# A change to a kernel

A Trainium2 kernel in Tile. Each change is traced through the code before it is run; then its result is given, and at the end why.

## The inputs

From the reference program:

~~~python
D_MODEL = 1024
BATCH = 1
SEQ = 512
DEPTH = 2
DEC_BATCH = 1
DEC_SEQ = 64
PAST_LEN = 1024
CHUNK = 64
EPS = 1e-6
GLA_HEADS = 4
GLA_KEY_DIM = D_MODEL // 2
GLA_VALUE_DIM = D_MODEL
GLA_DK = GLA_KEY_DIM // GLA_HEADS
GLA_DV = GLA_VALUE_DIM // GLA_HEADS
GLA_GATE_RANK = 16
GLA_GATE_NORM = 16.0
SSD_INNER = 2 * D_MODEL
SSD_HEADDIM = 64
SSD_HEADS = SSD_INNER // SSD_HEADDIM
SSD_GROUPS = 4
SSD_DSTATE = 128
CONV_WIDTH = 4
SSD_CONV_DIM = SSD_INNER + 2 * SSD_GROUPS * SSD_DSTATE
N_BRANCH = 2
IN_SPLITS = (GLA_KEY_DIM, GLA_KEY_DIM, GLA_VALUE_DIM, GLA_VALUE_DIM, GLA_GATE_RANK,
             SSD_INNER, SSD_CONV_DIM, SSD_HEADS, N_BRANCH * D_MODEL)
D_IN_PROJ = sum(IN_SPLITS)
PEER_HEADS = 8
PEER_NKEYS = 128
PEER_EXPERTS = PEER_NKEYS * PEER_NKEYS
PEER_DQ = 256
PEER_TOPK = 16
PEER_TOKEN_BLOCK = 128
kernel_name = "hybrid_gla_ssd_peer_streaming_step"
~~~

The reference program's inputs, by name, type and shape:

~~~text
x_prompt: float32 [1, 512, 1024]
x_sample: float32 [1, 64, 1024]
state_gla: float32 [2, 1, 4, 128, 256]
state_ssd: float32 [2, 1, 32, 64, 128]
state_conv: float32 [2, 1, 3, 3072]
c_prompt: float32 [1, 1024]
c_sample: float32 [1, 1024]
w_ada: float32 [2, 1024, 6144]
b_ada: float32 [2, 6144]
norm1_w: float32 [2, 1024]
w_in: float32 [2, 1024, 10288]
gla_gk_w2: float32 [2, 16, 512]
gla_gk_b: float32 [2, 512]
gla_norm_w: float32 [2, 256]
gla_proj: float32 [2, 1024, 1024]
ssd_conv_w: float32 [2, 4, 3072]
ssd_conv_b: float32 [2, 3072]
ssd_dt_bias: float32 [2, 32]
ssd_A_log: float32 [2, 32]
ssd_D: float32 [2, 32]
ssd_norm_w: float32 [2, 2048]
ssd_proj: float32 [2, 2048, 1024]
w_out: float32 [2, 1024, 1024]
norm2_w: float32 [2, 1024]
peer_wq: float32 [2, 1024, 2048]
peer_keys1: float32 [2, 8, 128, 128]
peer_keys2: float32 [2, 8, 128, 128]
peer_u: float32 [2, 16384, 1024]
peer_v: float32 [2, 16384, 1024]
final_norm_w: float32 [1024]
~~~

## The kernel

This version passes the check below. Parts that the changes do not touch are left out, as marked.

~~~python
import math
from contextlib import ExitStack
from itertools import islice
import concourse.bass as bass
import concourse.tile as tile
from concourse import mybir
from concourse._compat import with_exitstack
F32 = mybir.dt.float32
F32R = mybir.dt.float32r
I32 = mybir.dt.int32
U32 = mybir.dt.uint32
AF = mybir.ActivationFunctionType
ALU = mybir.AluOpType
PSUM = bass.MemoryType.PSUM
DRAM = bass.MemoryType.DRAM
P = 128
L = 2
D = 1024
KB = 8
NS = 64
NP = 512
T = NS + NP
HT = T // 2
EPS = 1e-6
TILES = [(0, NS)] + [(NS + P * i, P) for i in range(NP // P)]
NBLK = 128
EB = 128
GX = 32
GR = P // GX
GT = P + GX
TD = T - GT
QTILES = [(T - P, P)] + [(P * i, min(P, T - P - P * i)) for i in range((T - P + P - 1) // P)]
TG = 52
NG = TD // TG
GB = 8
LW = 4
UY = 6 * TD * 0.453e-3
# ... lines 38 to 48 stand in the diff
NC_ = 50
NF1, NF2 = 3, 3
FL, MA, MP = 1, 3, 2
AB = 2
MC = 1
SD = 1
GQ = 16
S1 = 58
R_GD = 0.38
R_GLA = 0.26
R_GN = 0.67
R_N0 = 0.9
R_N1 = 0.4
R_ADA = 0.44
SM = {}
_off = 0
for _n, _w in (("b_ada", 48), ("n1w", 8), ("n2w", 8), ("convw", 96), ("convb", 24), ("gkb", 4),
               ("gnw", 2), ("snw", 16), ("Dc", 16), ("prev", 72), ("fw", 8)):
    SM[_n] = (_off, _off + _w)
    _off += _w
NSM = _off
class Weights:
    def __init__(self, nc, raw, parts, raw_bufs, lead):
        self.nc, self.raw, self.parts = nc, raw, parts
        self.items, self.rt, self.sp = [], {}, {}
        self.nd = self.ns = 0
        self.rb, self.lead = raw_bufs, lead
        self.stop = 1 << 30
        self.dve = set()
        self.extra, self.nl = None, -1
        self.narrow = 1 << 30
    def widen(self, pool):
        self.extra, self.nl = pool, -1
        self.rb = 5 if pool else 3
    def add(self, aps, pool=None, tag="w"):
        for a in aps:
            self.items.append((a, self.parts if pool is None else pool, tag))
        return len(self.items) - len(aps)
    @staticmethod
    def width(a):
        return math.prod(a.shape[1:])
    def _load(self, i):
        a = self.items[i][0]
        self.nl += 1
        src = self.raw if self.extra is None or i >= self.narrow or self.nl % 5 < 3 else self.extra
        r = src.tile([P, self.width(a)], F32, name=f"raw{i}", tag="raw")
        self.nc.sync.dma_start(r if len(a.shape) == 2 else r.rearrange("p (b c) -> p b c", b=a.shape[1]), a)
        self.rt[i] = r
    def _split(self, i):
        a, pool, tag = self.items[i]
        pool = pool if pool is self.parts else pool[0]
        w = self.width(a)
        r = self.rt.pop(i)
# ... lines 102 to 106 left out
    def advance(self, upto):
        while self.ns < min(upto, self.stop, len(self.items)):
            while self.nd <= self.ns:
# ... lines 110 to 113 left out
        while self.nd < min(self.ns + (3 if self.nd >= self.narrow else self.rb), len(self.items)):
            self._load(self.nd)
            self.nd += 1
    def preload(self, upto):
        while self.nd < upto:
            self._load(self.nd)
            self.nd += 1
    def get(self, i):
        self.advance(i + 1 + self.lead)
        return self.sp.pop(i)
class Slots:
    def __init__(self, *tiles):
        self.free = list(tiles)
    def tile(self, shape, dtype, name=None, tag=None):
        return self.free.pop(0)[:, :shape[-1]]
def weave(main, *sides, drain=True):
    st = [[g, r, 0.0, True] for g, r in sides]
    for _ in main:
        for s in st:
            s[2] += s[1]
            while s[3] and s[2] >= 1.0:
                s[2] -= 1.0
                s[3] = next(s[0], None) is not None
# ... lines 137 to 140 left out
def pace(main, side):
    a = b = 0.0
    for t in main:
        a += t
        while b <= a:
            t = next(side, None)
# ... lines 147 to 155 left out
def hybrid_kernel(ctx, tc, A, O):
    nc = tc.nc
    PE, DV, AC, PO = nc.tensor, nc.vector, nc.scalar, nc.gpsimd
    ctx.enter_context(tc.manual_schedule())
    pool = lambda name, bufs=1, **k: ctx.enter_context(tc.tile_pool(name=name, bufs=bufs, **k))
    cst = pool("cst")
    hp = pool("hp")
# ... lines 163 to 167 left out
    def open_pairs(i):
        st = ExitStack()
        pairs[:] = [st, st.enter_context(tc.tile_pool(name=f"pp{i}", bufs=2, space=PSUM))]
# ... lines 171 to 193 left out
    fold = cst.tile([P, GX], F32, name="fold")
# ... lines 195 to 197 left out
    g_dram = [dram.tile([NG, P, (P + 16) * TG], F32, name=f"g_dram{l}") for l in range(L)]
    a_dram = [dram.tile([AH, P, TD], F32, name=f"a_dram{l}") for l in range(L)]
# ... lines 200 to 215 left out
    class SumSq:
# ... lines 217 to 220 left out
        def square(self, blk):
            sq = self.tp.tile([P, T], F32, name=f"{self.name}q{self.i}", tag=self.tag, bufs=self.bufs)
            AC.activation(sq, blk, AF.Square)
            self.pend.append(sq)
        def more(self, blk, eng=PO):
# ... lines 226 to 228 left out
        def block(self, b, blk):
            if b in (0, 6, 7):
                self.square(blk)
            else:
                self.more(blk, DV)
        def mm(self, keep=0):
            while len(self.pend) > keep:
                sq = self.pend.pop(0)
# ... lines 237 to 243 left out
    def modulate(x, r, sc, sh, name, t_, each):
        hi = hp.tile([P, KB, T], F32R, name=name + "hi", tag="hhi")
        lo = hp.tile([P, KB, T], F32R, name=name + "lo", tag="hlo")
# ... lines 247 to 259 left out
    def fan(blocks):
        def step(i, k, xh, xl):
            (hi, lo), mc, ps = blocks[i]
            ws = slice(k * mc, (k + 1) * mc)
            for j, (w, xx) in enumerate(((hi, xh), (hi, xl), (lo, xh))):
# ... lines 265 to 283 left out
    def cond_setup():
        c = cst.tile([P, KB, 2], F32, name="adac")
        nc.scalar.dma_start(c, A["cT"].rearrange("p (k s) -> p k s", s=2))
        for l in range(L):
            s_ = cst.tile([P, NSM], F32, name=f"sm{l}")
            nc.scalar.dma_start(s_, A["small"][l])
            sm.append(s_)
            mods.append(cst.tile([P, 48, 2], F32, name=f"mod{l}"))
# ... lines 292 to 297 left out
        silc.append(cp)
# ... lines 299 to 301 left out
    def ada_gen(tp, chunks, bufs):
# ... lines 303 to 315 left out
        for i, (l, n, kq) in enumerate(todo):
# ... lines 317 to 338 left out
            for c0, nm in ((2, "n1w"), (8, "n2w")):
                if n in (c0, c0 + 1):
                    o = 4 * (n - c0)
# ... lines 342 to 347 left out
    def mixer(l, x, r):
# ... lines 349 to 358 left out
        with tc.tile_pool(name=f"nm{l}", bufs=1) as tp:
            if x is None:
# ... lines 361 to 364 left out
                next(ada)
# ... lines 366 to 373 left out
                r = rstd_of(tp, sums, D, EPS, "x0")
# ... lines 375 to 379 left out
            alts[l][0].append(Slots(*(tp.tile([P, D], F32R, name=f"alt{l}_{i}") for i in range(2 * (NF1 - 2)))))
            W.stop = base + NF1
            pj = []
            for i in range(NF1):
                mc = 64 if i == 0 else P
                ps = pair(f"f{l}_{i}") if i == 2 else [pat(f"f{l}_{i}_{a}") for a in range(2)]
                pj.append((nxt(), mc, ps))
            t_ = tp.tile([P, KB, T], F32, name=f"nt{l}")
            hh, hl = modulate(x, r, sc1, sh1, f"n1_{l}", t_, fan(pj))
# ... lines 389 to 392 left out
        def proj(evac, src=None, nk=KB, mcols=P):
            xh, xl = src or (hh, hl)
            hi, lo = nxt()
            ps = ppt(f"pj{l}_{cur[0]}")
            for k in range(nk):
                ws = slice(k * mcols, (k + 1) * mcols)
                for j, (w, xx) in enumerate(((hi, xh), (hi, xl), (lo, xh))):
# ... lines 400 to 406 left out
        mst = ExitStack()
        bg = mst.enter_context(tc.tile_pool(name=f"bg{l}", bufs=1))
        def big(name, slot):
            return bg.tile([P, KB, T], F32, name=f"{name}{l}", tag=f"big{slot}")
        pfp = mst.enter_context(tc.tile_pool(name=f"pf{l}", bufs=2))
        sst = ExitStack()
        sg = sst.enter_context(tc.tile_pool(name=f"sg{l}", bufs=1))
        wk = sst.enter_context(tc.tile_pool(name=f"wk{l}", bufs=2))
# ... lines 415 to 433 left out
        for c0, n in TILES:
            DV.memset(rst[:, c0:c0 + 1], 0.0)
        att_sb = []
        for i in range(2):
            t_ = sg.tile([P, 4, P], F32, name=f"att{i}")
            PO.memset(t_, 0.0)
            att_sb.append(t_)
# ... lines 441 to 444 left out
        def gd_gen():
# ... lines 446 to 480 left out
            for t, (c0, n) in enumerate(TILES):
                pt = pat(f"dtp{l}_{t}")
                PE.transpose(pt[:n, 0:32], xx[:, c0:c0 + n], ident[o_, 32:64])
                PE.transpose(pt[:n, 32:64], dl[:, c0:c0 + n], ident[o_, 32:64])
# ... lines 485 to 489 left out
            for t, (c0, n) in enumerate(TILES):
# ... lines 491 to 497 left out
        vt = big("v", 1)[:, 0:8, :].rearrange("p k t -> p (k t)")[:, 0:4 * D].rearrange("p (t c) -> p t c", t=4)
        vs = sg.tile([NS, D], F32, name="vs", tag="Ss")
# ... lines 500 to 502 left out
        def v_evac(ps, b):
            f = pfp.tile([P, T], F32, name=f"vf{b}", tag="pf")
            AC.activation(halves(f), ps[:, :, :HT], AF.Copy)
            pend.append((b, f))
        def v_tr():
            while pend:
                b, f = pend.pop()
                pt, pu = pat(f"vp{l}_{b}"), pat(f"vu{l}_{b}")
                PE.transpose(pu[:NS, :P], f[:, 0:NS], ident)
                for t in range(4):
                    c0 = TILES[t + 1][0]
                    PE.transpose(pt[:, t * P:(t + 1) * P], f[:, c0:c0 + P], ident)
                DV.tensor_copy(vt[:, :, b * P:(b + 1) * P], pt.rearrange("p (t c) -> p t c", t=4))
                DV.tensor_copy(vs[:, b * P:(b + 1) * P], pu[:NS, :P])
        def qkv_gen():
# ... lines 518 to 520 left out
            for b in range(8):
                for i, _ in enumerate(proj(lambda ps: v_evac(ps, b))):
# ... lines 523 to 526 left out
        def conv(ps, cb, dst):
# ... lines 528 to 552 left out
            cq.extend([lambda: (tap(0), tap(1)), lambda: tap(2), act, fin])
        cq = []
        def staged(it):
            while True:
                if cq:
                    cq.pop(0)()
                if next(it, None) is None:
# ... lines 560 to 566 left out
        def gla_gen():
# ... lines 568 to 570 left out
            def prep(t):
                c0, n = TILES[t]
                cs = slice(c0, c0 + n)
                bs = bp[:, :, cs]
                mid, last = c0 + n // 2 - 1, c0 + n - 1
                qkt = hp.tile([P, 2, 4, P], F32, name=f"gqk{t}", tag="h2t")
                qik = wk.tile([P, 2, 4, P], F32, name=f"gqi{t}", tag="xw")
                def ex(src, sc, j):
                    e = wk.tile([P, 4, P], F32, name=f"ge{t}_{j}", tag="wt")[:, :, :n]
                    AC.activation(e, src, AF.Exp, scale=sc)
# ... lines 581 to 594 left out
            def scores(t):
# ... lines 596 to 598 left out
                qkt, qik, dec = pr.pop(t)
                at = pat(f"gat{l}_{t}").rearrange("p (h i) -> p h i", h=4)
# ... lines 601 to 615 left out
            for t, (c0, n) in enumerate(TILES):
                scores(t + 1)
                yield 1
                cs = slice(c0, c0 + n)
                zero = t == 1
                asb, kn, qik, dec = at_.pop(t)
                v = vtile(t)
                os_ = []
                for hb in range(2):
# ... lines 625 to 632 left out
                    os_.append(o)
# ... lines 634 to 651 left out
        def gla_norm():
            for h in range(4):
# ... lines 654 to 656 left out
                ss.more(qk[:, 2 * h + 1, :])
# ... lines 658 to 666 left out
        def ssd_gen(hf, xs, bc):
# ... lines 668 to 681 left out
            def mk_ab(t, g):
                if t < len(TILES) and t != 1:
# ... lines 684 to 687 left out
                    abq.append(ab)
            def prep(t):
                c0, n = TILES[t]
                cs = slice(c0, c0 + n)
                xd = hp.tile([P, 16, 64], F32, name=f"xd{t}", tag="h2t")
# ... lines 693 to 718 left out
            for t, (c0, n) in enumerate(TILES):
                cs = slice(c0, c0 + n)
                zero = t == 1
                xd, xw, bt, cbm, mb = pr.pop(t)
# ... lines 723 to 734 left out
                def intra(q, yi):
                    wt = wts.pop(q)
# ... lines 737 to 741 left out
                def inter(g):
                    ab = abq.pop(0)
# ... lines 744 to 816 left out
        gq = gate_gen(qk)
        weave(chain(conv_gen(1, xs1, bc1), islice(gq, GQ)), (ssd_gen(0, xs0, bc0), (31 + SD) / (46 + GQ)),
              (gla_norm(), R_GN))
        weave(chain(gq, gate_gen(xs0)), (ssd_gen(1, xs1, bc1), (31 + SD) / (S1 - GQ)))
        nc.sync.dma_start(O["conv"][l], cvo.rearrange("p a b c -> p (a b c)"))
        sst.close()
        mg = mst.enter_context(tc.tile_pool(name=f"mg{l}", bufs=1))
# ... lines 824 to 833 left out
        def norm_gen(xs, hf):
            for g in range(2):
                ss = SumSq(mg, 1, f"sn{l}_{hf}{g}", "ssq")
                for b in range(4):
                    (ss.more if b else ss.square)(xs[:, 4 * g + b, :])
# ... lines 839 to 851 left out
        if l == 0:
            ada = ada_gen(mg, [(0, n) for n in range(4, 12)] + [(1, n) for n in range(12)], 6)
            next(ada)
            side = [(ada, R_ADA)]
        weave(gate_gen(xs1), (chain(split_gen(oT, qk), norm_gen(xs0, 0)), R_N0))
        def sig_gen(src, out):
            for b in range(8):
# ... lines 859 to 863 left out
                yield from proj(lambda ps: out(b, th[0], ps), src)
# ... lines 865 to 889 left out
        ss = SumSq(mg, 3, f"n2s{l}", "ssq")
        def x_out(ps, b):
            for a, c, s in ((0, slice(0, NS), 0), (0, slice(NS, HT), 1), (1, slice(HT, T), 1)):
                pc = slice(c.start - a * HT, c.stop - a * HT)
                DV.scalar_tensor_tensor(x[:, b, c], ps[:, a, pc], ga1[:, b, s:s + 1], x[:, b, c],
                                        op0=ALU.mult, op1=ALU.add)
            if b >= 6:
                ss.mm()
            ss.block(b, x[:, b, :])
        for b in range(8):
            for _ in proj(lambda ps: x_out(ps, b), mT):
                pass
        nc.scalar.dma_start(xs_dram, x)
        spare = mg.tile([P, KB, T], F32R, name="spare", tag="phi")
        nt = mg.tile([P, KB, T], F32, name="n2t", tag="plo")
        sums = ss.sums()
        for g, _ in side:
            for _ in g:
                pass
        r = rstd_of(mg, sums, D, EPS, f"n2r{l}")
        alts[l][1].append(Slots(*(spare.rearrange("p k t -> p (k t)")[:, i * D:(i + 1) * D]
                               for i in range(2 * (NF2 - 2)))))
        W.stop = cur[0] + NF2
        pq = []
        for i in range(NF2):
            ps = pair(f"fq{l}_{i}") if i < 2 else [pat(f"fq{l}_{i}_{a}") for a in range(2)]
            pq.append((nxt(), P, ps))
        h2 = modulate(x, r, m[:, 32:40, :], m[:, 24:32, :], f"n2_{l}", nt, fan(pq))
        W.stop = 1 << 30
        W.advance(cur[0] + 1)
        mst.close()
        return h2, nxt, [q_[2] for q_ in pq]
    def v_plan():
        sums = [(1, 0, GB // 2)]
        for c in range(0, EB, GB):
            sums += [(0, c, c + GB), (1, c + GB // 2, min(c + GB // 2 + GB, EB))]
        return [(h, c, c == c0, c + 2 == c1) for h, c0, c1 in sums for c in range(c0, c1, 2)]
    def peer(l, h2, nxt, pq):
        hh, hl = h2
        m = mods[l]
        vpl = [None]
        plan = v_plan()
        ub, vb = {}, {}
        for i in range(AH):
            ub[i] = W.add([A["uT"][l, i]])
        for i, (h, c, _, _) in enumerate(plan):
            if AH <= i + LW < EB:
                ub[i + LW] = W.add([A["uT"][l, i + LW]])
            vb[i] = W.add([A["v"][l, c:c + 2, :, h * QF * P:(h + 1) * QF * P].rearrange("b e c -> e b c")],
                          *((vpl, "v") if i >= VF else ()))
            if VF < i < EB - LW and i % 4 < (2 if AH <= i + LW else 1):
                W.dve.add(vb[i])
# ... lines 942 to 947 stand in the diff
        gidx = hp.tile([P, P], I32, name=f"gidx{l}", tag="gidx")
        gw = hp.tile([P, P], F32, name=f"gw{l}", tag="gw")
        gidx2 = hp.tile([P, GX], I32, name=f"gidx2{l}", tag="gidx2")
        gw2 = hp.tile([P, GX], F32, name=f"gw2{l}", tag="gw2")
        def u_mm(b):
            hi, lo = W.get(ub[b])
            ps = pat(f"u{l}_{b}")
            ups[b] = ps
            for k in range(KB):
                ws = slice(k * P, (k + 1) * P)
                for j, (w, x) in enumerate(((hi, hh), (hi, hl), (lo, hh))):
                    PE.matmul(ps[:, :TD], w[:, ws], x[:, k, :TD], start=k == 0 and j == 0, stop=k == KB - 1 and j == 2)
                if k % 2 == 1 and k < KB - 1:
                    yield UY
        ups = {}
        def u_gen(b):
            yield from u_mm(b)
            ps = ups.pop(b)
            a = up.tile([P, TD], F32, name=f"ag{b}", tag="ag", bufs=3)
            AC.activation(a, ps[:, :TD], AF.Gelu)
            nc.scalar.dma_start(a_dram[l][b], a)
            yield UY
        def tokens(parts):
# ... lines 971 to 993 stand in the diff
                return lambda j, g: DV.scalar_tensor_tensor(g, g, 1.0, hold, op0=ALU.mult, op1=ALU.mult,
                                                            accum_out=a[:, j:j + 1])
            def vadd(w):
                def use(j, g):
                    if j == 0:
                        DV.tensor_scalar(hold, g, w[:, 0:1], None, op0=ALU.mult)
                    else:
                        DV.scalar_tensor_tensor(hold, g, w[:, j:j + 1], hold, op0=ALU.mult, op1=ALU.add)
                return use
            def weigh(w, a):
# ... lines 1004 to 1012 stand in the diff
                    PE.matmul(hold[:, k * GX:(k + 1) * GX], keep["g"][:, k * P:(k + 1) * P], fold, start=True, stop=True)
            def add_x():
# ... lines 1015 to 1020 stand in the diff
            def add():
                for k in range(KB):
                    DV.scalar_tensor_tensor(acc[:, k, T - P:T], hold[:, k * P:(k + 1) * P], ga2[:, k, 1:2],
# ... lines 1024 to 1045 stand in the diff
        nc.scalar.dma_start(keys, A["keys"][l])
        NQ = len(QTILES)
        s = t1.tile([P, NQ, 16, P], F32, name="s")
        v = t1.tile([P, NQ, 16, 16], F32, name="tv")
        ix = t1.tile([P, NQ, 16, 16], U32, name="tix")
        ixf = t1.tile([P, NQ, 8, 2, 16], F32, name="tixf")
        for ti, (c0, n) in enumerate(QTILES):
            if n < P:
                PO.memset(v[n:, ti], 0.0)
                PO.memset(ixf[n:, ti], 0.0)
        sc_q, tk_q = [], []
        def wq_evac(ps, b):
            qT = t1.tile([P, T], F32, name=f"qT{b}", tag="qT", bufs=3)
            for a in range(2):
                AC.activation(qT[:, H2[a]], ps[a][:, :HT], AF.Copy)
            sc_q.append((b, qT))
        def scores():
            while sc_q:
                b, qT = sc_q.pop(0)
                for t0 in range(0, NQ, 4):
                    ps = pat(f"sc{l}_{b}_{t0}")
                    for ti in range(t0, min(t0 + 4, NQ)):
                        c0, n = QTILES[ti]
                        PE.matmul(ps[:n, (ti - t0) * P:(ti - t0 + 1) * P], qT[:, c0:c0 + n], keys[:, b, :],
                                  start=True, stop=True)
                    n = min(QTILES[ti][1] for ti in range(t0, min(t0 + 4, NQ)))
                    w = min(4, NQ - t0)
                    AC.activation(s[:n, t0:t0 + w, b, :], ps[:n, :w * P].rearrange("p (t k) -> p t k", t=w), AF.Copy)
                tk_q.append(b)
        def top1():
            while tk_q:
                b = tk_q.pop(0)
                for ti, (c0, n) in enumerate(QTILES):
                    sb_ = s[:n, ti, b, :]
                    for j in range(2):
                        js = slice(8 * j, 8 * j + 8)
                        DV.max(v[:n, ti, b, js], sb_)
                        DV.max_index(ix[:n, ti, b, js], v[:n, ti, b, js], sb_)
                        if j == 0:
                            DV.match_replace(sb_, v[:n, ti, b, js], sb_, -3.0e38)
        def wq_gen():
            for b, ps in enumerate(pq):
                wq_evac(ps, b)
            for b in range(NF2, 16):
                hi, lo = nxt()
                ps = pair(f"wq{l}_{b}")
                for k in range(KB):
                    ws = slice(k * P, (k + 1) * P)
                    for j, (w, x) in enumerate(((hi, hh), (hi, hl), (lo, hh))):
                        for a in range(2):
                            PE.matmul(ps[a][:, :HT], w[:, ws], x[:, k, H2[a]],
                                      start=k == 0 and j == 0, stop=k == KB - 1 and j == 2)
# ... lines 1098 to 1103 left out
        bst = ExitStack()
        pb = bst.enter_context(tc.tile_pool(name=f"pb{l}", bufs=1, space=PSUM))
# ... lines 1106 to 1109 left out
        cidp = work[1][:, :8 * NC_].rearrange("p (h c) -> p h c", h=8)
        AC.activation(iotp, iota, AF.Copy)
        def top2_gen():
            yield 2.5
            scores()
            yield 2.5
            top1()
            yield 8
            cand = t1.tile([P, NQ, 8, NC_], F32, name="cand")
            cid = t1.tile([P, NQ, 8, NC_], F32, name="cid")
            for ti, (c0, n) in enumerate(QTILES):
                DV.tensor_copy(ixf[:n, ti].rearrange("p h s k -> p (h s) k"), ix[:n, ti])
            xv = ixf.rearrange("p t h s k -> p (t h) s k")
            DV.tensor_scalar(xv[:, :, 0, :], xv[:, :, 0, :], 128.0, None, op0=ALU.mult)
            vv = v.rearrange("p t (h s) k -> p (t h) s k", s=2)
            R = NQ * 8
            for eng, dst, src in ((DV, cand, vv), (DV, cid, xv)):
                dst = dst.rearrange("p t h c -> p (t h) c")
                o = 0
                for a, w in enumerate(LENS):
                    eng.tensor_tensor(dst[:, :, o:o + w], src[:, :, 0, a:a + 1].to_broadcast([P, R, w]),
                                      src[:, :, 1, 0:w], op=ALU.add)
                    o += w
                eng.tensor_tensor(dst[:, :, o:o + 8], src[:, :, 0, 8:16],
                                  src[:, :, 1, 0:1].to_broadcast([P, R, 8]), op=ALU.add)
            yield 6
            for ti, (c0, n) in enumerate(QTILES):
                sc = t1.tile([P, 8, 16], F32, name=f"tsc{ti}", tag="tsc", bufs=2)
                px = t1.tile([P, 8, 16], U32, name=f"tpx{ti}", tag="tpx")
                pf = t1.tile([P, 8, 16], F32, name=f"tpf{ti}", tag="tpf", bufs=2)
                eid = t1.tile([P, 8, 16], F32, name=f"teid{ti}", tag="teid", bufs=3)
                for h in range(8):
                    cd = cand[:n, ti, h, :]
                    for j in range(2):
                        js = slice(8 * j, 8 * j + 8)
                        DV.max(sc[:n, h, js], cd)
                        DV.max_index(px[:n, h, js], sc[:n, h, js], cd)
                        if j == 0:
                            DV.match_replace(cd, sc[:n, h, js], cd, -3.0e38)
                DV.tensor_copy(pf[:n], px[:n])
                DV.tensor_copy(cidp[:n], cid[:n, ti])
                yield 12.0 * n / P
                eqs = {}
                for h in range(8 + 3):
                    if h < 8:
                        eq = t1.tile([P, 16, NC_], F32, name=f"teq{ti}_{h}", tag="teq", bufs=4)
                        DV.tensor_tensor(eq[:n], pf[:n, h, :].unsqueeze(2).to_broadcast([n, 16, NC_]),
                                         iotp[:n, None, :NC_].to_broadcast([n, 16, NC_]), op=ALU.is_equal)
                        eqs[h] = eq
                    if 1 <= h < 9:
                        eq = eqs[h - 1]
                        DV.tensor_tensor(
# ... lines 1162 to 1168 stand in the diff
                if lag:
                    lag.pop(0)()
                lag.append(lambda ti=ti, c0=c0, n=n, g=g, tr=tr, eid=eid: tail(ti, c0, n, g, tr, eid))
                yield 4.5
            yield TL
            lag.pop(0)()
            yield 3 * TL
            while late:
                late.pop(0)()
        lag, late = [], []
        def tail(ti, c0, n, g, tr, eid):
            AC.activation(g, g, AF.Exp)
            rs = t1.tile([P, 8], F32, name=f"trs{ti}", tag="trs")
            DV.tensor_reduce(rs[:n], g, axis=mybir.AxisListType.X, op=ALU.add)
            DV.reciprocal(rs[:n], rs[:n])
            DV.tensor_tensor(g, g, rs[:n].unsqueeze(2).to_broadcast([n, 8, 16]), op=ALU.mult)
            ef = eid[:n].rearrange("p h k -> p (h k)")
            if ti == 0:
                DV.tensor_scalar(gidx, ef, float(l * EB * P), None, op0=ALU.add)
                return
            if c0 + n > TD:
                o = slice(TD - c0, TD - c0 + GX)
                ex = t1.tile([P, P], I32, name="tex")
                DV.tensor_scalar(ex[o], ef[o], float(l * EB * P), None, op0=ALU.add)
                for q in range(GR):
                    qs, js = slice(q * GX, (q + 1) * GX), slice(q * P // GR, (q + 1) * P // GR)
                    nc.sync.dma_start(gidx2[qs], ex[o, js])
                    nc.sync.dma_start(gw2[qs], tr[o, 2, js])
            ei = t1.tile([P, 2, P], I32, name=f"tei{ti}", tag="tei")
            DV.tensor_copy(ei[:n, 0, :], ef)
            DV.tensor_scalar(ei[:n, 1, :], ei[:n, 0, :], 127, None, op0=ALU.bitwise_and)
            DV.tensor_scalar(ei[:n, 0, :], ei[:n, 0, :], 7, None, op0=ALU.logical_shift_right)
            DV.tensor_copy(tr[:n, 0:2, :], ei[:n])
            while late:
                late.pop(0)()
            def tp():
                ps = pat(f"tt{l}_{ti}")
                for j in range(3):
                    PE.transpose(ps[:, j * P:j * P + n], tr[:n, j, :], ident[:n, :n])
                w = min(n, TD - c0)
                AC.activation(sT[:, :, c0:c0 + w], ps[:, :3 * P].rearrange("p (j c) -> p j c", j=3)[:, :, :w], AF.Copy)
            late.append(tp)
        gst = ExitStack()
        gtp = [None]
        def g_gen():
            gt = gtp[0]
            pend = []
            yield G0
            def finish(p):
                stg, q, oa, ob, gi = p
                ps = pat(f"gb{l}_{gi}_{q}").rearrange("p (t i) -> p t i", t=4)
                for j in range(4):
                    PE.matmul(ps[:, j, :], ob[:, j, :], oa[:, j, :], start=True, stop=True)
                AC.activation(stg[:, :, 4 * q:4 * q + 4], ps.rearrange("p t i -> p i t"), AF.Copy)
                if q == TG // 4 - 1:
                    n = P if gi < NG - 1 else P // 4
                    for i in range(0, P, n):
                        nc.scalar.dma_start(g_dram[l][gi, :, i * TG:(i + n) * TG],
                                            stg[:, i:i + n, :].rearrange("p i t -> p (i t)"))
            for gi in range(NG):
                stg = gt.tile([P, P, TG], F32, name=f"stg{gi}", tag="stg", bufs=2)
                for q in range(TG // 4):
                    t0 = gi * TG + q * 4
                    oa = gt.tile([P, 4, P], F32, name=f"oa{t0}", tag="oa", bufs=5)
                    ob = gt.tile([P, 4, P], F32, name=f"ob{t0}", tag="ob", bufs=5)
                    if q % 4 < 2:
                        DV.tensor_tensor(oa, sT[:, 0, t0:t0 + 4].unsqueeze(2).to_broadcast([P, 4, P]),
                                         iotp[:, None, :].to_broadcast([P, 4, P]), op=ALU.is_equal)
                    elif q % 4 == 2:
                        for j in range(4):
                            AC.activation(oa[:, j, :], iota, AF.Abs, scale=-1.0, bias=sT[:, 0, t0 + j:t0 + j + 1])
                        AC.activation(oa, oa, AF.Relu, scale=-1.0, bias=1.0)
                    else:
                        for j in range(4):
                            PO.tensor_scalar(oa[:, j, :], iota, sT[:, 0, t0 + j:t0 + j + 1], None, op0=ALU.is_equal)
                    for j in range(4):
                        tk = t0 + j
                        DV.tensor_scalar(ob[:, j, :], iotp, sT[:, 1, tk:tk + 1], sT[:, 2, tk:tk + 1],
                                         op0=ALU.is_equal, op1=ALU.mult)
# ... lines 1248 to 1253 stand in the diff
                yield GC
        def us_gen(a, b):
            for i in range(a, b):
                yield from u_gen(i)
        uit = us_gen(0, AH - UT)
        pace(uit, top2_gen())
        st.close()
        gtp[0] = gst.enter_context(tc.tile_pool(name=f"gt{l}", bufs=1))
        pace(uit, g_gen())
        for _ in chain(uit, us_gen(AH - UT, AH)):
# ... lines 1264 to 1275 stand in the diff
        W.widen(dst_.enter_context(tc.tile_pool(name=f"rq{l}", bufs=2)))
        gtile, ag, ws = {}, {}, {}
        def load_g(b):
            if b % 4 == 0 and b < EB:
                t_ = dp.tile([P, NG, 4 * TG], F32, name=f"gt{b}", tag="gt", bufs=2)
                nc.sync.dma_start(
                    t_, g_dram[l].rearrange("g p c -> p g c")[:, :, b * TG:(b + 4) * TG])
                for i in range(4):
                    gtile[b + i] = t_
        def load_a(b):
            if b < AH:
                a = dp.tile([P, TD], F32, name=f"ar{b}", tag="ag", bufs=4)
                nc.sync.dma_start(a, a_dram[l][b])
                ag[b] = a
        stages = []
        def weight(b):
            load_g(b + 3)
            load_a(b + 3)
            if b < AH:
                ps = pat(f"w{l}_{b}")
                AC.activation(ps[:, :TD], ag.pop(b), AF.Copy)
            else:
                ps = ups.pop(b)
                AC.activation(ps[:, :TD], ps[:, :TD], AF.Gelu)
            wh = dp.tile([P, TD], F32R, name=f"wh{b}", tag="wh", bufs=VB)
            wl = dp.tile([P, TD], F32R, name=f"wl{b}", tag="wl", bufs=VB)
            def mul():
                pv = ps[:, :TD].rearrange("p (g t) -> p g t", t=TG)
                o = b % 4 * TG
                DV.tensor_tensor(pv, pv, gtile.pop(b)[:, :, o:o + TG], op=ALU.mult)
            def high():
                AC.activation(wh, ps[:, :TD], AF.Copy)
            def low():
                DV.tensor_tensor(wl, ps[:, :TD], wh.bitcast(F32), op=ALU.subtract)
                ws[b] = (wh, wl)
            stages.extend([mul, high, low])
        def stage(n=1):
            for _ in range(n):
                if stages:
                    stages.pop(0)()
        def dense():
            load_g(0)
            for b in range(3):
                load_a(b)
            for b in range(LW):
                weight(b)
            stage(6)
            seen = set()
            for i, (h, c, begin, end) in enumerate(plan):
                b = i + LW
                if AH <= b < EB:
                    for _ in u_mm(b):
                        yield 6 * RU
                    yield 6 * RU
                if b < EB:
                    weight(b)
                if res and not begin:
                    residual(res.pop(0))
                    if end and res:
                        residual(res.pop(0))
                if h == 0 and c == EB - GB:
                    for _ in gat[0]:
                        pass
                vh, vl = W.get(vb[i])
                for q in range(QF):
                    d, ps = h * QF + q, accs[q]
                    for k in range(2):
                        wh, wl = ws[c + k]
                        ds_ = slice((k * QF + q) * P, (k * QF + q + 1) * P)
                        for j, (vv_, ww) in enumerate(((vh, wh), (vh, wl), (vl, wh))):
                            PE.matmul(ps, vv_[:, ds_], ww, start=begin and k == 0 and j == 0,
                                      stop=end and k == 1 and j == 2)
                    stage(3 if q == QF - 1 else 1)
                    if end:
                        done = c + 2
                        if done > (EB - 2 * GB if h == 0 else EB - 3 * GB // 2):
                            combine(d, ps, done == EB)
                        elif d not in seen:
                            seen.add(d)
                            DV.tensor_copy(acc[:, d, :TD], ps)
                        else:
                            DV.tensor_tensor(acc[:, d, :TD], acc[:, d, :TD], ps, op=ALU.add)
                        if done == (EB - 2 * GB if h == 0 else EB - 3 * GB // 2):
                            res.append(d)
                            xb[d] = dp.tile([P, TD], F32, name=f"xb{d}", tag="ag", bufs=4)
                            nc.sync.dma_start(xb[d], xs_dram[:, d, :TD])
                    yield 6
        res, xb = [], {}
        accs = [w_[:, :TD] for w_ in work] + [pat(f"va{l}_{i}")[:, :TD] for i in range(2)]
        ga2 = m[:, 40:48, :]
        sq_ = []
        def residual(b):
            t_ = xb.pop(b)
            for s_, c in ((0, slice(0, NS)), (1, slice(NS, TD))):
                DV.scalar_tensor_tensor(acc[:, b, c], acc[:, b, c], ga2[:, b, s_:s_ + 1], t_[:, c],
                                        op0=ALU.mult, op1=ALU.add)
        def combine(b, ps, last):
            for s_, c in ((0, slice(0, NS)), (1, slice(NS, TD))):
                DV.scalar_tensor_tensor(acc[:, b, c], ps[:, c], ga2[:, b, s_:s_ + 1], acc[:, b, c],
                                        op0=ALU.mult, op1=ALU.add)
            if last:
                if not sq_:
                    sq_.append(SumSq(dp, 3, f"xo{l}", "gt", 2))
# ... lines 1379 to 1391 stand in the diff
        ss = sq_[0]
        if l + 1 < L:
            nc.sync.dma_start(xs_dram, acc)
        r = rstd_of(acx, ss.sums(), D, EPS, f"xr{l}")
        W.widen(None)
        dst_.close()
        bst.close()
        if l + 1 < L:
            open_pairs(l + 1)
        ctx_x[0] = accp
        return acc, r
    ctx_x = [None]
    bases, alts = {}, {}
    def add_mixer(l):
        first, second = alts[l] = [], []
        w = [A["wgd"][l]] + [A["wblk"][l, i] for i in range(NBLK)]
        bases[l] = W.add(w[:2])
        W.add(w[2:NF1], first)
        q0 = 1 + NBLK - 16
        W.add(w[NF1:q0 + 2])
        W.add(w[q0 + 2:q0 + NF2], second)
        W.add(w[q0 + NF2:])
    add_mixer(0)
    cond_setup()
    x = r = None
    for l in range(L):
        x, r = peer(l, *mixer(l, x, r))
    for k in range(KB):
        if k % 3 == 2:
            AC.activation(x[:, k, :], x[:, k, :], AF.Copy, scale=smc(0, "fw")[:, k:k + 1])
            PO.tensor_mul(x[:, k, :], x[:, k, :], r)
        else:
            DV.scalar_tensor_tensor(x[:, k, :], x[:, k, :], smc(0, "fw")[:, k:k + 1], r, op0=ALU.mult, op1=ALU.mult)
        nc.sync.dma_start(O["y"][:, k, :], x[:, k, :])
    ctx_x[0].close()
def _lay(i):
    import numpy as np
    f = lambda a: np.ascontiguousarray(np.asarray(a, dtype=np.float32))
    g = {k: np.asarray(v) for k, v in i.items()}
    def blocks(w):
        n = w.shape[1] // P
        return w.reshape(w.shape[0] // P, P, n, P).transpose(2, 1, 0, 3).reshape(n, P, -1)
    def col(w):
        return w.reshape(-1, P).T
    A = {}
    x = np.concatenate([g["x_sample"][0], g["x_prompt"][0]], 0)
    A["xT"] = x.T.reshape(KB, P, T).transpose(1, 0, 2)
    c = np.concatenate([g["c_sample"], g["c_prompt"]], 0)
    A["cT"] = c.T.reshape(KB, P, 2).transpose(1, 0, 2).reshape(P, KB * 2)
    A["w_ada"] = g["w_ada"].reshape(L, KB, P, 12, 512).transpose(0, 3, 2, 1, 4)
    small, wblk, wgd = [], [], []
    for l in range(L):
# ... lines 1444 to 1446 left out
        gd = np.concatenate([gl, np.zeros((D, 16), w.dtype), dt], 1)
        wgd.append(gd.reshape(KB, P, 64).transpose(1, 0, 2).reshape(P, KB * 64))
        bx = blocks(xbc)
        bz, bg, bt = blocks(z), blocks(go), blocks(gt)
        gp, sp0, sp1 = blocks(g["gla_proj"][l]), blocks(g["ssd_proj"][l][:1024]), blocks(g["ssd_proj"][l][1024:])
        h0 = [16, 17, 20, 21] + list(range(8))
        h1 = [18, 19, 22, 23] + list(range(8, 16))
        seq = [blocks(q), blocks(k), blocks(v), bx[h0], bx[h1], bg, bz[:8], bz[8:],
               np.stack([bt[:8], gp], 1).reshape(16, P, -1), sp0,
               np.stack([bt[8:], sp1], 1).reshape(16, P, -1), blocks(g["w_out"][l]), blocks(g["peer_wq"][l])]
        wblk.append(np.concatenate(seq, 0))
# ... lines 1458 to 1460 left out
        small.append(np.concatenate([
# ... lines 1462 to 1473 left out
    A["u"] = g["peer_u"].reshape(L * EB * P, D)
    A["v"] = g["peer_v"].reshape(L, EB, P, D)
    return {k: f(v) for k, v in A.items()}
_OUTS = {"y": (P, KB, T), "gla": (L, 2, P, 4, 256), "ssd": (L, 2, 2, P, 16, 64), "conv": (L, P, 144)}
def _unlay(r):
    import numpy as np
    y = np.asarray(r["y"]).transpose(1, 0, 2).reshape(D, T).T
# ... lines 1481 to 1495 left out
def kernel(**inputs):
    from concourse.bass_utils import run_bass_kernel_spmd as run
    A = _lay(inputs)
    nc = _build({k: v.shape for k, v in A.items()})
    r = run(nc, [{"in_" + k: v for k, v in A.items()}], core_ids=[0])
    return _unlay({k: r.results[0]["out_" + k] for k in _OUTS})
~~~

## The check

Each version is built for the chip and then run in the instruction-level simulator with its race detector on. The run must end, and the outputs must be finite and agree with the reference within bounds. A version can fail by a data race, a semaphore race, a deadlock, NaN or inf, wrong values, a read of memory that it has not written, or a refusal by the build. The simulator fills memory that was never written with NaN and refuses most reads of bytes that still belong to an earlier tile. Tile gives a tile its slot at its first write; tiles of one tag take their slots in the order in which the code first writes them, while other ready work may be reordered; a deadlock over slots is found when the kernel is built.

## Change 1, to the kernel above

~~~diff
--- before.py
+++ after.py
@@ -38,11 +38,13 @@
 VB = 8
 VF = 1
 LG = 5
-AH = 84
+LA = 2
+GE = 0.6
+AH = 100
 UT = 5
 QF = 4
 RU = 1.7
-GC = 1.02
+GC = 1.8
 G0 = 4
 TL = 3.0
 LENS = [16, 8, 5, 4, 3, 2, 2, 2]
@@ -942,6 +944,8 @@
         W.stop = vb[VF]
         if l + 1 < L:
             add_mixer(l + 1)
+        accp = ExitStack()
+        gq = accp.enter_context(tc.tile_pool(name=f"gq{l}", bufs=LA + 1))
         pst = ExitStack()
         up = pst.enter_context(tc.tile_pool(name=f"up{l}", bufs=1))
         sT = up.tile([P, 3, TD], F32, name="sT")
@@ -971,23 +975,32 @@
             for k in range(KB):
                 for i, x in enumerate(parts):
                     PE.matmul(hold[:, k * P:(k + 1) * P], x[:, k, :], identr, start=i == 0, stop=i == 1)
-        def copies(x, i):
-            r = gp.tile([P, KB, P], F32R, name=f"rep{i}", tag="g")
+        def copies(x, i, take):
+            r = take([P, KB, P], F32R, f"rep{i}")
             AC.activation(r.rearrange("p k (c t) -> p k c t", c=GR),
                           x[:, :, TD:TD + GX].unsqueeze(2).to_broadcast([P, KB, GR, GX]), AF.Copy)
             return r
         def gather():
-            act = dp.tile([P, P], F32, name="act")
-            act2 = dp.tile([P, GX], F32, name="act2")
+            act = hp.tile([P, P], F32, name="act", tag="act")
+            act2 = hp.tile([P, GX], F32, name="act2", tag="act2")
             table = {"u": A["u"], "v": A["v"].rearrange("l b e d -> (l b e) d")}
             steps, gts, keep = [], {}, {}
+            free, held, grown = [gq] * (LA + 1), {}, []
+            def take(shape, dtype, name):
+                if late_ and not grown:
+                    grown.append(1)
+                    free.extend([late_[0]] * (LG + 1 - LA))
+                held[name] = free.pop(0)
+                return held[name].tile(shape, dtype, name=name, tag="g")
+            def give(*names):
+                free.extend(held.pop(n) for n in names)
             def rows(name, idx, use):
                 def begin(j):
-                    g = gts[j] = gp.tile([P, D], F32, name=f"g{name}{j}", tag="g")
+                    g = gts[j] = take([P, D], F32, f"g{name}{j}")
                     PO.indirect_dma_start(out=g, out_offset=None, in_=table[name[0]],
                                           in_offset=bass.IndirectOffsetOnAxis(ap=idx[:, j:j + 1], axis=0))
                 for j in range(idx.shape[1]):
-                    steps.append((lambda j=j: begin(j), lambda j=j: use(j, gts.pop(j))))
+                    steps.append((lambda j=j: begin(j), lambda j=j: (use(j, gts.pop(j)), give(f"g{name}{j}"))))
             def then(*fs):
                 steps.extend((None, f) for f in fs)
             def dot(a):
@@ -1004,9 +1017,9 @@
                 AC.activation(a, a, AF.Gelu)
                 DV.tensor_mul(w, w, a)
             def copy(c0, c1):
-                keep["g"] = gp.tile([P, D], F32, name=f"gacc{c0}", tag="g")
+                keep["g"] = take([P, D], F32, f"gacc{c0}")
                 AC.activation(keep["g"], hold, AF.Copy)
-                keep["x"] = gp.tile([P, KB, c1 - c0], F32, name=f"xg{c0}", tag="g")
+                keep["x"] = take([P, KB, c1 - c0], F32, f"xg{c0}")
                 nc.sync.dma_start(keep["x"], xs_dram[:, :, c0:c1])
             def fold_x():
                 for k in range(KB):
@@ -1015,6 +1028,7 @@
                 hv = hold[:, :KB * GX].rearrange("p (k t) -> p k t", k=KB)
                 DV.tensor_tensor(hv, hv, ga2[:, :, 1:2].to_broadcast([P, KB, GX]), op=ALU.mult)
                 DV.tensor_tensor(acc[:, :, TD:T - P], hv, keep["x"], op=ALU.add)
+                give(f"gacc{TD}", f"xg{TD}")
             def turn():
                 for k in range(KB):
                     PE.transpose(hold[:, k * P:(k + 1) * P], keep["g"][:, k * P:(k + 1) * P], ident)
@@ -1024,22 +1038,31 @@
                                             keep["x"][:, k, :], op0=ALU.mult, op1=ALU.add)
             then(lambda: tokens([x[:, :, T - P:T] for x in (hh, hl)]))
             rows("u", gidx, dot(act))
-            then(lambda: keep.update(r=[copies(x, i) for i, x in enumerate((hh, hl))]), None,
-                 lambda: tokens(keep.pop("r")))
+            then(lambda: keep.update(r=[copies(x, i, take) for i, x in enumerate((hh, hl))]), None,
+                 lambda: (tokens(keep.pop("r")), give("rep0", "rep1")))
             rows("ux", gidx2, dot(act2))
             then(None, lambda: weigh(gw2, act2))
             rows("vx", gidx2, vadd(gw2))
             then(None, lambda: copy(TD, T - P), None, fold_x, add_x, lambda: weigh(gw, act))
             rows("v", gidx, vadd(gw))
             then(None, lambda: copy(T - P, T), None, turn, add)
-            n = len(steps) + LG
-            gat.append(n)
+            gat[1] = len(steps) + LG
             yield 1
-            for i in range(n):
-                for s_, k in ((i, 0), (i - LG, 1)):
-                    if 0 <= s_ < len(steps) and steps[s_][k]:
-                        steps[s_][k]()
+            begun = used = 0
+            while used < len(steps):
+                if begun < len(steps):
+                    if steps[begun][0]:
+                        steps[begun][0]()
+                    begun += 1
+                if begun - used > (LG if late_ else LA) or begun == len(steps):
+                    if steps[used][1]:
+                        steps[used][1]()
+                    used += 1
+                gat[1] -= 1
                 yield 1
+        gat, late_ = [None, 0], []
+        gat[0] = gather()
+        next(gat[0])
         st = ExitStack()
         t1 = st.enter_context(tc.tile_pool(name=f"pk{l}", bufs=1))
         keys = t1.tile([P, 16, P], F32, name="keys")
@@ -1162,7 +1185,11 @@
                             eq[:n], eq[:n], cidp[:n, h - 1:h, :].to_broadcast([n, 16, NC_]), op=ALU.mult)
                     if h >= 3:
                         DV.tensor_reduce(eid[:n, h - 3, :], eqs.pop(h - 3)[:n], axis=mybir.AxisListType.X, op=ALU.add)
-                    yield 2.95 if h < 8 else 0.98
+                    more = 0.0
+                    if ti >= 2 and h % 2:
+                        next(gat[0])
+                        more = 1.25
+                    yield (2.95 if h < 8 else 0.98) + more
                 tr = t1.tile([P, 3, P], F32, name=f"ttr{ti}", tag="ttr", bufs=3) if ti else None
                 g = (gw if ti == 0 else tr[:, 2, :])[:n].rearrange("p (h k) -> p h k", h=8)
                 DV.tensor_tensor(g, sc[:n], sc[:n, :, 0:1].to_broadcast([n, 8, 16]), op=ALU.subtract)
@@ -1248,6 +1275,8 @@
                     pend.append((stg, q, oa, ob, gi))
                     if len(pend) > 3:
                         finish(pend.pop(0))
+                    if int((gi * (TG // 4) + q + 1) * GE) > int((gi * (TG // 4) + q) * GE):
+                        next(gat[0])
                     yield GC
             for p in pend:
                 finish(p)
@@ -1264,12 +1293,11 @@
             pass
         gst.close()
         pst.close()
-        accp = ExitStack()
         acx = accp.enter_context(tc.tile_pool(name=f"acx{l}", bufs=1))
         acc = acx.tile([P, KB, T], F32, name=f"acc{l}")
         dst_ = ExitStack()
         dp = dst_.enter_context(tc.tile_pool(name=f"dp{l}", bufs=1))
-        gp = dst_.enter_context(tc.tile_pool(name=f"gp{l}", bufs=LG + 2))
+        late_.append(dst_.enter_context(tc.tile_pool(name=f"gp{l}", bufs=LG + 1 - LA)))
         vpl[0] = dst_.enter_context(tc.tile_pool(name=f"vp{l}", bufs=3))
         W.stop, W.lead = (bases[l + 1] + 2 if l + 1 < L else 1 << 30), 2
         W.narrow = W.stop - 2
@@ -1379,13 +1407,11 @@
                 if b >= 6:
                     sq_[0].mm()
                 sq_[0].block(b, acc[:, b, :])
-        gat = []
-        gat.append(gather())
-        next(gat[0])
+        more = gat[1] + 2
         whole = sum(24 + 24 * RU * (AH <= i + LW < EB) for i in range(len(plan) - 6 - 2))
         done = 0.0
         for n in dense():
-            done += n * (gat[1] + 2) / whole
+            done += n * more / whole
             while done >= 1.0:
                 done -= 1.0
                 next(gat[0], None)
~~~

### Trace

1. Hunks in order.
- Constants: `LA`, `GE` are new; `AH` 84→100, `GC` 1.02→1.8. `AH` sizes `a_dram` and sets the order of the u weights.
- A pool `gq` with bufs=3 is opened on `accp`, below `pst`.
- `gather`: `act`/`act2` move to `hp`; tiles come from `take`/`give` over `gq` and `late_[0]`.
- `add_x` gives back two names, and `tokens` gives back rep0/rep1.
- The stepping loop has `begun`/`used` counters; `gat`, `late_` are made before `t1`.
- `top2_gen` and `g_gen` call `next(gat[0])`.
- `gp` has 4 bufs instead of 7; `dense` is paced by `more`.

2. Names at first use. `next(gat[0])` runs the body of `gather` up to `yield 1`. That allocates `act`, `act2`, builds closures and writes `gat[1]`, and `gat, late_ = [None, 0], []` stands just before it. `hold`, `acc` and `ga2` are only read inside later lambdas. `hold` is defined in an omitted line. The complete stretch where `acc` and `dp` open has no definition of it, so the definition is elsewhere. The `pb` region (1106 to 1109), ahead of `top2_gen`, is the likely place. Whether `hold` overlaps `work` cannot be read. `iotp` and `cidp` lie in `work`, and `accs` uses `work` beside a live `hold` during `dense`, so sharing would already break the sums there.

3. Step count: 1 + 128 + 3 + 32 + 2 + 32 + 6 + 128 + 5 = 337, so `gat[1]` = 342. Early calls: ti = 2, 3, 4 with h = 1, 3, 5, 7, 9 give 15. `g_gen` has 8·13 = 104 turns, and int(62.4) = 62. Total 77. Step 0 is `tokens` and steps 1..128 are row gathers "u". Hence only "u" rows run early; `gidx2`, `copies`, `acc` and `xs_dram` are untouched, and the bare `next` cannot meet StopIteration.

4. Is `gidx` written before the first gather? `lag.append(... tail(0))` is at the end of ti=0, and `lag.pop(0)()` at the end of ti=1 runs it, writing `DV.tensor_scalar(gidx, ...)`. The first `next` is at ti=2, h=1, and begins step 0, which has no begin. The next call, h=3, reads `idx[:, 0:1]`. The write is earlier in the code, and the dependence is through one tile, so it is ordered.

5. Early slots. Trip 1: begun=1. Trip 2: u0 taken. Trip 3: u1 taken, 3>2, so `tokens` runs, used=1. Trip 4: u2 taken (three tiles held), then u0 is used and given. Every later trip pops the single free entry, then gives one back. `free` has three entries, never empty at a pop. `dot` for u0 follows `tokens`, so `hold` is written first. Trip 77 leaves begun=77, used=75.

6. Late slots. The first late `take` extends `free` by 5+1−2 = 4, total 7, which matches `bufs=LG + 1 - LA` = 4 plus 3. The gap grows 2→5 without a use, then 6→5. Six row tiles at most.
At `copies`: the six open steps are copies, None, tokens, ux0..ux2, so 3+2 = 5 tiles. Two trips later ux3, ux4 make 7, and then `tokens` gives rep0 and rep1. Exactly 7, so no pop from an empty list.
At `copy(TD, T - P)`: v0 plus two = 3. By `add_x` v0..v3 plus two = 6, and the names gacc416/xg416 match. At the end the last pair is not returned, but nothing is begun after it.

7. Returns are out of order: rep0/rep1 come back while ux0 is live. Can a pool demand a slot whose holder is not yet finished in code order? Each `take` counts per pool, and slots come from a pool of free slots, so live tiles per pool never exceed 3 and 4. A give always follows the last access in the code. Waits therefore point backward only, with no cycle.

8. Ending of the generator: the trip that reaches begun=337 uses one, leaving 5. Total trips 342, equal to the initial `gat[1]`. After 77, `more` = 265+2. `for _ in gat[0]` at h=0, c=120 drains the rest before the last `combine` of any d, so the `SumSq` over `acc[:, b, :]` sees the written tail columns.

9. `AH`=100. Items: ub0..99, vb0, ..., and from i=96 ub100 stands before vb96; `dense` calls `u_mm(b)` at b=i+4=100, i=96, then `W.get(vb[96])`. Same order. `load_a(b+3)` ends at b=96, i=92. The tag `ag` is next written by `xb` when done=112 for h=0, at i=109. All ar tiles are read by then, and 4 slots hold the four `xb`. `a_dram` is [AH,...], so block 99 fits.

10. Pace. The main side now has 95·4·1.13 = 430. The side: top2 about 240+18.75 = 259, g 4+107·1.8 = 197, total 456. Before: 357 against about 350. So the u blocks can now end before `g_gen` does. Does `pace` drain the side afterwards? Lines 147 to 155 are omitted. `weave` has a `drain` option, and the missing lines leave room for a drain, but this stays unproved. Without it, unfinished `g_dram` parts would be read. If the side is drained, the `next(gat[0])` count of step 3 holds.

11. Space. pk phase: t1 sums to keys 8192, s 40960, v/ix/ixf 15360, cand/cid 16000, qT 6912, teq 12800, ttr 4608 and small ones, about 110.5 KB (10^3 bytes); up 9984; gq 12288: about 132.8. The former dense phase: acc 18432, the two `rstd_of` tiles in `acx` 4608, gt 13312, ag 6656, wh/wl 26624, gp 28672, about 24576 for vp, rq 8192, act 640: about 131.7. The pk phase exceeds it by some 1 KB, while mixer phases, whose sums are hidden, may be higher. `hp` gains 640 bytes everywhere. The total cannot be formed. In the next layer's norm phase `gq` stays open beside `acc`; only about 18 KB for `nt` and 8 KB of alts are visible there.

12. Operands. `DV.scalar_tensor_tensor(g, g, 1.0, hold, ...)` has one PSUM tensor and one SBUF tensor, which PSUM access by VectorE allows. The gather is issued from PO and touches SBUF and DRAM only. `tokens` closes each k group (start, stop) before the next `start` clears bits in that bank, so the skill's zero-region rule costs nothing. In layer 1 `act` reuses its `hp` slot after layer 0's `weigh`. All 128 columns of it are written by accum_out before `AC.activation(a, a, AF.Gelu)`.

13. Weighing. No certain fault is found. Open risks are the hidden space total, then the drain in `pace`, then where `hold` lives. The riskiest new access is the early gather's read of `gidx`, closed by `lag.pop(0)()` at ti=1. Slot counts close exactly at 7. The forecast is a pass.

Verdict before the run: it passes the check (chance of passing: 77 in 100).

### Result

The version passed the check. It also gave the right result on a Trainium2 chip.

## Why change 1 passed

A near version deadlocked:

~~~text
DeadlockException: Deadlock detected!
Tile rep1_18916 (needed by I-18917, InstActivation from kernel.py::980) is waiting for a slot of tag 'g' of pool 'gp0' (bufs=4); all of that tag's slots are held by gux0_18854, gux1_18892, gux2_18910, rep0_18914.
Tile raw271_18928 (needed by I-18929, InstDMACopy from kernel.py::97) is waiting for a slot of tag 'raw' of pool 'rq0' (bufs=2); all of that tag's slots are held by raw266_18691, raw267_18740.
If the tiles on a line above must be live at the same time, raise bufs= for their tag or give some of them another tag.
  line 1517, in kernel: nc = _build({k: v.shape for k, v in A.items()})
  line 1511, in _build: with tile.TileContext(nc) as tc:
~~~

From that version to this one:

~~~diff
--- before.py
+++ after.py
@@ -976,6 +976,6 @@
                 for i, x in enumerate(parts):
                     PE.matmul(hold[:, k * P:(k + 1) * P], x[:, k, :], identr, start=i == 0, stop=i == 1)
-        def copies(x, i):
-            r = late_[0].tile([P, KB, P], F32R, name=f"rep{i}", tag="g")
+        def copies(x, i, take):
+            r = take([P, KB, P], F32R, f"rep{i}")
             AC.activation(r.rearrange("p k (c t) -> p k c t", c=GR),
                           x[:, :, TD:TD + GX].unsqueeze(2).to_broadcast([P, KB, GR, GX]), AF.Copy)
@@ -985,14 +985,21 @@
             act2 = hp.tile([P, GX], F32, name="act2", tag="act2")
             table = {"u": A["u"], "v": A["v"].rearrange("l b e d -> (l b e) d")}
-            steps, gts, keep, cnt = [], {}, {}, [0]
+            steps, gts, keep = [], {}, {}
+            free, held, grown = [gq] * (LA + 1), {}, []
+            def take(shape, dtype, name):
+                if late_ and not grown:
+                    grown.append(1)
+                    free.extend([late_[0]] * (LG + 1 - LA))
+                held[name] = free.pop(0)
+                return held[name].tile(shape, dtype, name=name, tag="g")
+            def give(*names):
+                free.extend(held.pop(n) for n in names)
             def rows(name, idx, use):
                 def begin(j):
-                    cnt[0] += 1
-                    src = gq if not late_ or cnt[0] % (LG + 2) <= LA else late_[0]
-                    g = gts[j] = src.tile([P, D], F32, name=f"g{name}{j}", tag="g")
+                    g = gts[j] = take([P, D], F32, f"g{name}{j}")
                     PO.indirect_dma_start(out=g, out_offset=None, in_=table[name[0]],
                                           in_offset=bass.IndirectOffsetOnAxis(ap=idx[:, j:j + 1], axis=0))
                 for j in range(idx.shape[1]):
-                    steps.append((lambda j=j: begin(j), lambda j=j: use(j, gts.pop(j))))
+                    steps.append((lambda j=j: begin(j), lambda j=j: (use(j, gts.pop(j)), give(f"g{name}{j}"))))
             def then(*fs):
                 steps.extend((None, f) for f in fs)
@@ -1011,7 +1018,7 @@
                 DV.tensor_mul(w, w, a)
             def copy(c0, c1):
-                keep["g"] = late_[0].tile([P, D], F32, name=f"gacc{c0}", tag="g")
+                keep["g"] = take([P, D], F32, f"gacc{c0}")
                 AC.activation(keep["g"], hold, AF.Copy)
-                keep["x"] = late_[0].tile([P, KB, c1 - c0], F32, name=f"xg{c0}", tag="g")
+                keep["x"] = take([P, KB, c1 - c0], F32, f"xg{c0}")
                 nc.sync.dma_start(keep["x"], xs_dram[:, :, c0:c1])
             def fold_x():
@@ -1022,4 +1029,5 @@
                 DV.tensor_tensor(hv, hv, ga2[:, :, 1:2].to_broadcast([P, KB, GX]), op=ALU.mult)
                 DV.tensor_tensor(acc[:, :, TD:T - P], hv, keep["x"], op=ALU.add)
+                give(f"gacc{TD}", f"xg{TD}")
             def turn():
                 for k in range(KB):
@@ -1031,6 +1039,6 @@
             then(lambda: tokens([x[:, :, T - P:T] for x in (hh, hl)]))
             rows("u", gidx, dot(act))
-            then(lambda: keep.update(r=[copies(x, i) for i, x in enumerate((hh, hl))]), None,
-                 lambda: tokens(keep.pop("r")))
+            then(lambda: keep.update(r=[copies(x, i, take) for i, x in enumerate((hh, hl))]), None,
+                 lambda: (tokens(keep.pop("r")), give("rep0", "rep1")))
             rows("ux", gidx2, dot(act2))
             then(None, lambda: weigh(gw2, act2))
~~~

The place most easily broken is the turn from the `u` rows to the `ux` rows. When `copies` runs, the open steps are `copies`, an empty one, `tokens`, ux0, ux1 and ux2. Two replicas must therefore fit beside three row tiles, and ux3 and ux4 follow before `tokens` gives the replicas back: seven tiles for 3 + 4 slots.

The code keeps this right with `held[name] = free.pop(0)`. A tile comes from whichever pool has an entry, and `give` returns that same pool only after the last use.

The near version chose by count, `cnt[0] % (LG + 2) <= LA`, and always took replicas from `late_[0]`. For ux0, ux1 and ux2 the count is 129, 130 and 131, with remainders 3, 4 and 5, so all three fell in `gp0`. With rep0 that makes four of `bufs=4`, exactly the holders the message names, and rep1 is the fifth. The ux tiles are released only by `dot(act2)`, which reads `hold` after `tokens`, and `tokens` needs rep1, so the cycle closes. The `raw271` line is likely a consequence further along; the message does not link the two.

The deciding rule, from the message and code: in each pool, the live tiles of a tag must fit the `bufs` of that tag in that pool, since a total of seven does not help.

The trace in hindsight. Step 6, with step 7, decided it: five tiles at `copies`, seven before `tokens`, bounded per pool at 3 and 4. The recount agrees: 337 steps, 342 trips, 15 + 62 = 77 early. Step 10 rested on the left-out body of `pace`; step 11 on hidden mixer totals and the split lines; step 2 on the unseen definition of `hold`. The pass shows that the space fits, that nothing needed was left unfinished by `pace`, and that `hold` does no harm where it lies; the chip run also gave the right result.

To carry over. When a ring of equal buffers is split over two pools, count the live tiles in each pool at the step that takes extra tiles between rows, not only their sum. A fixed modulo rule drifts from actual releases when some tiles are taken outside its count or returned out of order, whereas a free list that remembers each tile's pool does not.
